# A change to a kernel

A Trainium2 kernel in raw Bass. Each change is traced through the code before it is run; then its result is given, and at the end why.

## The inputs

From the reference program:

~~~python
D_MODEL = 1024
BATCH = 1
SEQ = 256
DEPTH = 1
D_MIX = D_MODEL
ATT_HEADS = 8
ATT_KV_HEADS = 2
ATT_HEAD_DIM = D_MIX // 16
ATT_WIDTH = ATT_HEADS * ATT_HEAD_DIM
ATT_KV_WIDTH = ATT_KV_HEADS * ATT_HEAD_DIM
WINDOW = 128
MLSTM_HEADS = 4
MLSTM_WIDTH = D_MIX - ATT_WIDTH
MLSTM_HEAD_DIM = MLSTM_WIDTH // MLSTM_HEADS
MLSTM_CHUNK = 64
QK_CONV_WIDTH = 4
IN_COLS = ATT_WIDTH + 2 * ATT_KV_WIDTH + 4 * MLSTM_WIDTH + 2 * MLSTM_HEADS
X_HEADS = 4
X_HEAD_DIM = D_MODEL // X_HEADS
MEM_LEN = 256
D_FF = 2816
FFN_CONV_WIDTH = 3
RMS_EPS = 1e-6
NEG_BIG = -1e30
DEPTH_2 = 2
N_MIXERS = 4
LN_EPS = 1e-5
NEG_INF = -1e30
BIG = 1e9
D_FF_2 = -(-8 * D_MODEL // (3 * 256)) * 256
CONV_WIDTH = 31
NSA_HEAD_DIM = 64
NSA_HEADS = D_MODEL // NSA_HEAD_DIM
NSA_KV_GROUPS = 4
NSA_CMP_BLOCK = 32
NSA_CMP_STRIDE = 16
NSA_SLC_BLOCK = 64
NSA_TOP_N = 16
NSA_LOCAL_BLOCKS = 2
NSA_WINDOW = 512
NSA_Q_CHUNK = 32
ROPE_THETA = 500000.0
ROPE_DIMS = NSA_HEAD_DIM // 4
S5_GROUP = 16
S5_STATE = 64
def setup_inputs(seed=0):
    out = dict(first_inputs(seed))
    for name, value in second_inputs(seed + 1).items():
        if name != "x":
            out[name + "_2"] = value
    return out
def setup_inputs(seed=0):
    import zlib
    import numpy as np
    out = dict(_drawn_inputs(seed))
    spreads = {}
    factors = {'norm_mix_g': 5.297,
     'conv_qk_b': 8.0,
     'attn_sinks': 2.783,
     'norm_xattn_g': 8.0,
     'norm_mem_g': 8.0,
     'norm_ffn_g': 3.213,
     'conv_ffn_b': 4.577,
     'norm_mix_2': 3.796,
     'norm_ffn_2': 3.145,
     'conv_b_in_2': 3.833,
     'conv_ln_g_2': 3.6,
     'conv_ln_b_2': 4.326,
     'nsa_q_gain_2': 8.0,
     'nsa_k_gain_2': 8.0,
     'nsa_cmp_pos_2': 35.148,
     'nsa_cmp_b1_2': 27.48}
    for name, (base, spread) in spreads.items():
        noise = np.random.default_rng([zlib.crc32(name.encode()), seed]).standard_normal(out[name].shape)
        drawn = base * np.exp(spread * noise) if base else spread * noise
        out[name] = jnp.asarray(drawn.astype(out[name].dtype))
    for name, factor in factors.items():
        out[name] = (out[name] * factor).astype(out[name].dtype)
    return out
~~~

## The kernel

This version passes the check below. Parts that the changes do not touch are left out, as marked.

~~~python
from contextlib import ExitStack
import numpy as np
import concourse.bass as bass
from concourse import mybir
F32 = mybir.dt.float32
F32R = mybir.dt.float32r
BF16 = mybir.dt.bfloat16
I32 = mybir.dt.int32
ACT = mybir.ActivationFunctionType
ALU = mybir.AluOpType
AX = mybir.AxisListType
P = 128
D = 1024
T = 256
KT = D // P
NT = T // P
HALF = 64
ATT_HEADS, ATT_KV, ATT_DIM = 8, 2, 64
ATT_W = ATT_HEADS * ATT_DIM
WINDOW = 128
ML_HEADS, ML_DIM = 4, 128
ML_W = ML_HEADS * ML_DIM
QK_TAPS = 4
X_HEADS, X_DIM = 4, 256
FF = 2816
# ... lines 26 to 33 stand in the diff
N_CMP = (T - CMP_BLOCK) // CMP_STRIDE + 1
CMP_W = 16
# ... lines 36 to 49 left out
VECS = [
# ... lines 51 to 57 stand in the diff
VEC_AT = {}
VEC_N = 0
for _name, _n in VECS:
# ... lines 61 to 67 stand in the diff
    at, n = {}, 0
# ... lines 69 to 74 left out
WEIGHTS = {
    "w_gates": (KT, GATE_COLS), "w_in": (KT, PAIR), "w_out": (KT, PAIR), "wq_x": (KT, PAIR),
    "wkv_x": (KT, PAIR), "wo_x": (KT, PAIR), "w_up": (KT, PAIR), "w_down": (FT_PART, P),
    "ffn_in_0": (KT, PAIR), "ffn_out_0": (FT_PART, P), "ffn_in_1": (KT, PAIR), "ffn_out_1": (FT_PART, P),
# ... lines 79 to 85 stand in the diff
    + [("w_up", i) for i in range(FT)] + [("w_down", i) for i in range(2 * KT)]
    + [("conv_in", i) for i in range(8)] + [("conv_out", i) for i in range(4)]
# ... lines 88 to 116 left out
def unit_tables():
    at, released, low, halves, dve, pool = {}, [], [], 0, 0, 0
# ... lines 119 to 145 left out
UNIT_AT, UNIT_RELEASED, UNIT_LOW = unit_tables()
# ... lines 147 to 149 left out
SWA_VALUES = [5, 6, 6, 7]
# ... lines 151 to 153 left out
CROSS_VALUES = [3, 5, 3, 5]
# ... lines 155 to 163 left out
def running(counts):
# ... lines 165 to 167 left out
        out.append(total)
# ... lines 169 to 175 stand in the diff
gates_done gate_forget gate_log gate_softplus gate_scanned gate_a gate_turned gate_cols
swa_scored swa_top swa_exp swa_scaled swa_turned swa_pt_act swa_pt_dve swa_valued swa_hi swa_lo
mqk_conv mqk_tanh mqk_done mo_tanh mo_done
ml_exponent ml_qk ml_end ml_exp ml_end_exp ml_score ml_summed ml_abs ml_out ml_hi ml_lo
x_scored x_top x_exp x_scaled x_turned x_pt x_valued x_hi x_lo
# ... lines 181 to 187 stand in the diff
cmp_zero cmp_pos nsa_zero cmp_clear cmp_first cmp_tanh_in cmp_tanh cmp_hidden cmp_second cmp_kept
# ... lines 189 to 191 left out
class Steps:
    def __init__(self, sem):
        self.sem, self.n = sem, 0
    def add(self, instruction):
        self.n += 1
        return instruction.then_inc(self.sem, 1)
def build(nc, dram, out_dram):
    ctx = ExitStack()
    with ctx:
        def sb(name, width, dt=F32, scope=ctx):
            return scope.enter_context(nc.sbuf_tensor(name, [P, width], dt))
        S = {n: ctx.enter_context(nc.semaphore(n)) for n in SIGNALS}
        raw_ring = sb("raw_ring", RAW_SLOTS * UNIT)
        high_ring = sb("high_ring", SPLIT_SLOTS * UNIT, F32R)
        low_ring = sb("low_ring", SPLIT_SLOTS * UNIT, F32R)
        x = sb("x", KT * T)
        squares = sb("squares", KT * T)
# ... lines 209 to 215 stand in the diff
        pos_i = rope_cos[:, :].bitcast(I32)
        norm_diag = sb("norm_diag", NT * P)
        scale_rows = sb("scale_rows", T)[:, :]
        banks = [ctx.enter_context(nc.psum_tensor(f"bank{i}", [P, BANK], F32)) for i in range(8)]
# ... lines 220 to 223 left out
        def vec(name, i=0, n=1):
            return vecs[:, VEC_AT[name] + i:VEC_AT[name] + i + n]
        def const(name):
            table, at = (c32, C32_AT) if name in C32_AT else (c16, C16_AT)
            a, n = at[name]
            return table[:, a:a + n]
# ... lines 230 to 243 left out
        col_a, col_b, col_c, col_d, token_scale = (column(NT) for _ in range(5))
# ... lines 245 to 247 left out
        kv_scope, mix_scope = ExitStack(), ExitStack()
# ... lines 249 to 258 left out
        mqk = sb("mqk", 8 * T, F32, mix_scope)
        mqkt = tiles(mqk, 8)
# ... lines 261 to 267 stand in the diff
        swa_pt = vc[:, 2 * BANK:4 * BANK]
        wide = T + P
        expw, scw = ([gate_rows[:, (2 * i + j) * wide:(2 * i + j + 1) * wide] for i in range(2)] for j in range(2))
# ... lines 271 to 294 left out
        conf_scope = ExitStack()
        U_PAD = CONV_TAPS - 1
        u = sb("u", KT * (U_PAD + T), F32, conf_scope)[:, :].rearrange("p (k t) -> p k t", k=KT)
        conv, conv_th, conv_spare = (sb(n, w, F32, conf_scope)[:, :] for n, w in
# ... lines 299 to 311 stand in the diff
        q, kz, vz = nsa_buf("q", KT * T), nsa_buf("k", 2 * 2 * 2 * T), nsa_buf("v", NT * 2 * 2 * 2 * P)
        nsa_small = nsa_buf("small", SMALL)
        csrc = [nsa_buf("compress0", 3 * T), squares[:, 5 * T:8 * T]]
        o = Operand("nsa_o", KT, nsa_scope)
# ... lines 316 to 322 stand in the diff
        qt = tiles(q)
        kzt = kz.rearrange("p (b g r t) -> p b g r t", b=2, g=2, r=2)
        vzt = vz.rearrange("p (k b r g d) -> p k b r g d", k=NT, b=2, r=2, g=2)
# ... lines 326 to 340 left out
        def unit_view(ring, slot, name):
            kt, cols = WEIGHTS[name]
# ... lines 343 to 358 left out
        def two(p):
            return slice(2 * p, 2 * p + 2)
        def kept(eng, name, n):
            who, value = LINEAR_READ[LINEAR_AT[name, n]]
            eng.wait_ge(S["lin_read_" + who], value)
        def sync_program(sp):
            def load(n):
                name, i = ORDER[n]
                if n >= RAW_SLOTS:
                    by_dve, by_pool = UNIT_LOW[n - RAW_SLOTS]
                    sp.wait_ge(S["weights_lo"], by_dve)
                    if shared_with_pool(n - RAW_SLOTS):
                        sp.wait_ge(S["weights_lo_pool"], by_pool)
                s = n % RAW_SLOTS
                sp.dma_start(unit_view(raw_ring, s, name), dram[name][i]).then_inc(S[f"slot{s}_in"], 16)
            sp.dma_start(vecs[:, :], dram["vecs"]).then_inc(S["vecs_in"], 16)
            load(0)
            for i in range(4):
                cols = slice(2 * i * T, 2 * (i + 1) * T)
                sp.dma_start(x[:, cols], dram["x"][:, cols]).then_inc(S[f"x{i}_in"], 16)
# ... lines 379 to 385 stand in the diff
            sp.dma_start(pos_i, dram["positions"]).then_inc(S["positions_in"], 16)
            for n in range(RAW_SLOTS, len(ORDER)):
                load(n)
            for i in range(4):
                kept(sp, "down2", i)
                cols = slice(2 * i * T, 2 * (i + 1) * T)
                sp.dma_start(out_dram[:, cols], x[:, cols]).then_inc(S["stored"], 16)
            sp.wait_ge(S["stored"], 64)
        def tensor_program(pe):
            waited = set()
            def mm(out, lhs, rhs, start, stop):
                return pe.matmul(out, lhs, rhs, start=start, stop=stop, skip_group_check=True)
# ... lines 398 to 449 left out
            def ones_sums(bank, src, k0, first, stop):
                m = None
                for k in range(2):
                    for t in range(NT):
                        m = mm(bank[:, t:t + 1], src[:, k0 + k, t * P:(t + 1) * P], const("ones")[:, 0:1],
                               first and k == 0 and t == 0, stop and k == 1)
                return m
            def spread(bank, at):
                mm(bank[:, at:at + P], const("ones"), norm_diag[:, 0:P], True, True)
                return mm(bank[:, at + P:at + 2 * P], const("ones"), norm_diag[:, P:2 * P], True, True)
# ... lines 460 to 471 left out
            def swa_scores(n):
                t, g = SWA[n]
                half, keys = slice(g * HALF, (g + 1) * HALF), (t + 1) * P
# ... lines 475 to 523 left out
            def mlstm_scores(hd):
                pick = const("pick")[G, hd * P:(hd + 1) * P]
                ex, qk, em = banks[3], banks[4], banks[5]
                if hd == 0:
                    pe.wait_ge(S["gate_scanned"], 2)
                    pe.wait_ge(S["swa_pt_act"], 4)
                    pe.wait_ge(S["swa_pt_dve"], 2)
# ... lines 531 to 539 stand in the diff
                qt_, kt_ = mqkt[:, hd, :], mqkt[:, 4 + hd, :]
                mm(qk[:, 0:T], kt_[:, 0:P], qt_, True, True)
# ... lines 542 to 548 stand in the diff
                pe.wait_ge(S["ml_score"], hd + 1)
                if hd == 0:
                    kept(pe, "mv1", 1)
# ... lines 552 to 624 left out
            def twice_rows():
                pe.wait_ge(S["twice_diag"], 2)
                spread(banks[3], 0).then_inc(S["twice_spread"], 1)
# ... lines 628 to 662 stand in the diff
                m.then_inc(S["conv_squares_summed"], 1)
                pe.wait_ge(S["conv_root_diag"], 2)
                spread(banks[2], T).then_inc(S["conv_root_spread"], 1)
# ... lines 666 to 668 left out
                unit = UNIT_AT["conv_out", 0]
# ... lines 670 to 681 left out
            def rot_spread(r):
                ex, bank = spares[r % 4], banks[4 + r % 2]
# ... lines 684 to 689 left out
            def rot_turn(r):
# ... lines 691 to 694 left out
                mm(bank[:, :], const("rotate"), raws[r % 4], True, True).then_inc(S["rot_turned"], 1)
            def compress_first(c):
# ... lines 697 to 701 left out
                if c == 1:
                    pe.wait_ge(S["norm_rows"], 6)
                    kept(pe, "nsa_in", 1)
                    pe.wait_ge(S["w1_in"], 16)
                else:
                    pe.wait_ge(S["rot_done"], 1)
                    pe.wait_ge(S["cmp_kept"], 1)
                    pe.wait_ge(S["w1_in"], 32)
                for l in range(CMP_BLOCK):
                    m = mm(view, w[:, l, :], s3[:, :, l:l + span:CMP_STRIDE], l == 0, l == CMP_BLOCK - 1)
# ... lines 712 to 717 stand in the diff
                else:
                    pe.wait_ge(S["cmp_hidden"], 2)
                    m = mm(banks[2][:, T:T + 2 * N_CMP].rearrange("p (g n) -> p g n", g=2), w2[:, 0:P], hid_v[:, :, 0:N_CMP], True, True)
# ... lines 721 to 779 left out
            def nsa_project():
                unit, split = UNIT_AT["nsa_out", 0], [None, None]
# ... lines 782 to 798 left out
            def nsa():
                unit = UNIT_AT["nsa_in", 0]
# ... lines 801 to 849 left out
            for k in range(KT):
                ready(k)
# ... lines 852 to 858 stand in the diff
                m = mm3(lin_bank("ak", 0)[:, 0:T], (hi[:, k, 0:P], lo[:, k, 0:P]), (h.hi[:, k, :], h.lo[:, k, :]),
# ... lines 860 to 889 left out
            unit = UNIT_AT["wkv_x", 0]
# ... lines 891 to 928 left out
        def vector_program(dve):
            step = Steps(S["dve_step"])
            def last_step():
                dve.wait_ge(step.sem, step.n)
            def low(n):
                hi, lo = unit_split(n)
                raw = unit_raw(n)
                for i, ks in enumerate(unit_halves(n)):
                    if i == 1 and shared_with_pool(n):
                        continue
                    dve.wait_ge(S["weights_hi"], 2 * n + i + 1)
                    dve.tensor_tensor(lo[:, ks, :], raw[:, ks, :], hi[:, ks, :], ALU.subtract).then_inc(S["weights_lo"], 1)
# ... lines 941 to 955 left out
            def diagonals(col, sem):
                for t in range(NT):
                    dve.tensor_scalar(norm_diag[:, t * P:(t + 1) * P], const("ident"), col[:, t:t + 1], None,
                                      ALU.mult).then_inc(sem, 1)
# ... lines 960 to 976 left out
            def gate_sums():
# ... lines 978 to 980 left out
                dve.tensor_tensor(gi, banks[7][G, 0:T], scale_rows[G, :], ALU.mult).then_inc(S["gate_forget"], 1)
                dve.wait_ge(S["gate_forget"], 2)
                dve.tensor_scalar(gf, gf, vec("b_f")[G, :], None, ALU.add).then_inc(S["gate_log"], 1)
                step.add(dve.tensor_scalar(gi, gi, vec("b_i")[G, :], None, ALU.add))
                step.add(dve.memset(gneg, 1.0))
            def gate_scans():
# ... lines 987 to 991 left out
                dve.tensor_tensor(ga, gi, gb_, ALU.subtract).then_inc(S["gate_a"], 1)
                dve.wait_ge(S["gate_a"], 1)
                step.add(dve.memset(gz, 0.0))
# ... lines 995 to 1002 stand in the diff
                dve.tensor_copy(a_cols, banks[2][:, 0:NT * ML_HEADS]).then_inc(S["gate_cols"], 1)
            def conv_qk(n):
# ... lines 1005 to 1010 left out
                for i in range(QK_TAPS):
                    for c in range(2):
                        src, w = r[:, c, i:i + T], vec("conv_qk_w", i * KT + 2 * n + c)
                        if i == 0:
                            step.add(dve.tensor_scalar(y[:, c, :], src, w, vec("conv_qk_b", 2 * n + c), ALU.mult, ALU.add))
                        else:
                            dve.wait_ge(step.sem, marks[c])
                            tap = dve.scalar_tensor_tensor(out=y[:, c, :], in0=src, scalar=w, in1=y[:, c, :],
# ... lines 1019 to 1021 left out
                            else:
                                tap.then_inc(S["mqk_conv"], 1)
# ... lines 1024 to 1028 left out
            def out_gate(n):
                dst = mo[:, 2 * n * T:2 * (n + 1) * T]
# ... lines 1031 to 1066 left out
            def swa_low(n):
                t, g = SWA[n]
                rows, ts = slice(g * HALF, (g + 1) * HALF), slice(t * P, (t + 1) * P)
# ... lines 1070 to 1099 left out
                    step.add(dve.tensor_scalar(posf, posf, const("inv_freq"), None, ALU.mult))
# ... lines 1101 to 1205 left out
            def twice_scale():
# ... lines 1207 to 1218 left out
                dve.reciprocal(col_b, col_a).then_inc(S["twice_inverse"], 1)
# ... lines 1220 to 1229 left out
            def rescale_x():
                dve.wait_ge(S["twice_squared"], 4)
                for k in range(KT):
                    dve.scalar_tensor_tensor(out=xt[:, k, :], in0=xt[:, k, :], scalar=vec("norm_final_g", k),
                                             in1=banks[3][:, 0:T], op0=ALU.mult, op1=ALU.mult).then_inc(S["x_rescaled"], 1)
# ... lines 1235 to 1253 stand in the diff
                    if n > 0:
                        dve.wait_ge(S["conv_u"], n)
# ... lines 1256 to 1259 left out
                for c in range(2):
                    k = 2 * i + c
                    dve.wait_ge(S["conv_gate"], k + 1)
                    dve.scalar_tensor_tensor(out=u[:, k, U_PAD:], in0=conv_spare[:, c * T:(c + 1) * T],
# ... lines 1264 to 1276 stand in the diff
                dve.reciprocal(col_b, col_a).then_inc(S["conv_inverse"], 1)
                dve.wait_ge(S["conv_root"], 1)
# ... lines 1279 to 1285 stand in the diff
                    if p >= 1:
                        dve.wait_ge(S["conv_hi"], p)
                        dve.tensor_tensor(conv_act.lo[:, two(p - 1), :], convt[:, two(p - 1), :],
                                          conv_act.hi[:, two(p - 1), :], ALU.subtract).then_inc(S["conv_lo"], 1)
# ... lines 1290 to 1307 stand in the diff
                    add_to_x("conv_out", n)
# ... lines 1309 to 1313 left out
            def rot_scale(r):
                s_a, s_b, s_c = rot_cols[r]
                ex = spares[r % 4]
# ... lines 1317 to 1321 left out
                dve.tensor_copy(ex.rearrange("p (a d) -> p a d", a=8),
                                s_c.unsqueeze(2).broadcast_to([P, 8, HALF])).then_inc(S["rot_spread_in"], 1)
# ... lines 1324 to 1329 left out
            def rot_add(r):
                raw, rot, shape = raws[r % 4], spares[r % 4], [P, 2, T]
# ... lines 1332 to 1340 left out
                if rot_dst[r] is None:
                    dve.wait_ge(S["nsa_zero"], 2)
                    for g in range(2):
                        half = slice(g * HALF, (g + 1) * HALF)
# ... lines 1345 to 1348 left out
            def compress_first(c):
# ... lines 1350 to 1368 left out
                for g in range(2):
                    half, shape = slice(g * HALF, (g + 1) * HALF), [HALF, 2, NSA_R, N_CMP]
# ... lines 1371 to 1416 left out
                    step.add(dve.tensor_tensor(p, p, const("cmp_seen")[:, t * CMP_W:(t + 1) * CMP_W].unsqueeze(1).broadcast_to(
                        [P, heads, CMP_W]), ALU.mult))
# ... lines 1419 to 1435 left out
            def nsa():
                unit = UNIT_AT["nsa_in", 0]
# ... lines 1438 to 1494 left out
            low(0)
            for p in range(KT // 2):
# ... lines 1497 to 1503 stand in the diff
            bank = arrived("ak", 0)
# ... lines 1505 to 1597 left out
        def gpsimd_program(pool):
            step = Steps(S["pool_step"])
            def low_second_half(n):
                hi, lo = unit_split(n)
                raw, ks = unit_raw(n), unit_halves(n)[1]
                pool.wait_ge(S["weights_hi"], 2 * n + 2)
                pool.tensor_tensor(lo[:, ks, :], raw[:, ks, :], hi[:, ks, :], ALU.subtract).then_inc(S["weights_lo_pool"], 1)
            def norm_total(i):
                total = squares[:, 0:2 * T]
                pool.wait_ge(S["norm_squared"], 4 * i + 2)
                pool.tensor_tensor(total, total, squares[:, 2 * T:4 * T], ALU.add).then_inc(S["norm_added"], 1)
# ... lines 1609 to 1632 stand in the diff
                for c in range(2):
                    pool.memset(csrc[c][:, 2 * T:3 * T], 0.0).then_inc(S["cmp_zero"], 1)
                    pool.wait_ge(S["cmp_zero"], c + 1)
                    pool.tensor_copy(csrc[c][:, 2 * T:2 * T + CMP_BLOCK],
                                     vec("cmp_pos", c * CMP_BLOCK, CMP_BLOCK)).then_inc(S["cmp_pos"], 1)
# ... lines 1638 to 1646 left out
            for n in range(12, 20):
# ... lines 1648 to 1659 stand in the diff
            compress_positions()
            norm_total(6)
        def scalar_program(act):
            step = Steps(S["act_step"])
            def last_step():
                act.wait_ge(step.sem, step.n)
            def high(n):
# ... lines 1667 to 1672 left out
                for ks in unit_halves(n):
                    act.activation(hi[:, ks, :], raw[:, ks, :], ACT.Copy).then_inc(S["weights_hi"], 1)
# ... lines 1675 to 1683 left out
            def load_sqrt():
                act.activation(warm, warm, ACT.Sqrt)
# ... lines 1686 to 1705 left out
            def tanh_mo(n):
                dst = mo[:, 2 * n * T:2 * (n + 1) * T]
# ... lines 1708 to 1759 left out
            def cross_exp(n):
# ... lines 1761 to 1765 left out
                for j in range(2):
                    m = act.activation(p[:, j, :], banks[CROSS_SCORES[n]][:, j * T:(j + 1) * T], ACT.Exp, bias=neg[:, j:j + 1],
                                       scale=X_DIM ** -0.5, accum_out=den[:, j:j + 1])
# ... lines 1769 to 1783 left out
            def ffn(f, s, after_add):
                w = ffns[f]
                norm_root(s)
                for n in range(FT):
# ... lines 1788 to 1797 left out
                    else:
                        kept(act, f"up{f}", n)
                        act.activation(w.hidden.hi[:, two(i), :], pairs_of(w.y[b]), ACT.Copy).then_inc(S[f"up{f}_hi"], 1)
# ... lines 1801 to 1813 left out
            def twice_pair(p):
# ... lines 1815 to 1817 left out
                for k in (2 * p, 2 * p + 1):
                    act.activation(h.hi[:, k, :], xt[:, k, :], ACT.Copy, scale=both_gains[:, k:k + 1]).then_inc(S["h_hi"], 1)
# ... lines 1820 to 1835 stand in the diff
                act.wait_ge(S["twice_inverse"], 2)
                act.activation(token_scale, col_b, ACT.Sqrt).then_inc(S["twice_root"], 1)
                for n in range(8):
                    high(unit + n + 3)
                    if n % 2 == 0:
                        kept(act, "conv_in", n)
# ... lines 1842 to 1854 stand in the diff
                    act.wait_ge(S["conv_scaled"], p + 1)
                    for k in (2 * p, 2 * p + 1):
                        act.activation(convt[:, k, :], convt[:, k, :], ACT.Silu, scale=vec("ln_g", k),
                                       bias=vec("ln_b", k)).then_inc(S["conv_silu"], 1)
                    act.wait_ge(S["conv_silu"], 2 * p + 2)
                    act.activation(conv_act.hi[:, two(p), :], convt[:, two(p), :], ACT.Copy).then_inc(S["conv_hi"], 1)
# ... lines 1861 to 1866 left out
            def load_w1(c):
                act.dma_start(w1, dram["cmp_w1"][c]).then_inc(S["w1_in"], 16)
# ... lines 1869 to 1881 left out
            def vsw_tile(v, t):
# ... lines 1883 to 1885 left out
                dst = vzt[:, t, v, :, :, :].rearrange("p r g d -> p r (g d)")
# ... lines 1887 to 1896 left out
            def nsa_exp(n):
# ... lines 1898 to 1907 left out
                for i in range(heads):
                    m = act.activation(p[:, i * keys:(i + 1) * keys], bank[:, i * keys:(i + 1) * keys], ACT.Exp, bias=neg[:, i:i + 1],
                                       scale=NSA_DIM ** -0.5, accum_out=den[:, i:i + 1])
                m.then_inc(S["n_exp"], 1)
            def nsa_turned(n):
# ... lines 1913 to 1916 left out
                act.activation(n_pt[n % 2][:, 0:width], banks[4 + n % 2][:, 0:width], ACT.Copy).then_inc(S["n_pt"], 1)
            def nsa_high(n):
# ... lines 1919 to 1923 left out
                act.activation(o.hi[:, hs, ts], banks[6 + b % 2][:, :].rearrange("p (h q) -> p h q", h=NSA_R),
                               ACT.Copy).then_inc(S["n_hi"], 1)
            def nsa():
# ... lines 1927 to 1932 stand in the diff
                    high(unit + n + 3)
# ... lines 1934 to 2082 left out
def constants():
# ... lines 2084 to 2090 left out
    pick = np.zeros((P, ML_HEADS, P), np.float32)
# ... lines 2092 to 2101 left out
            freq[b + o:b + o + ROPE_HALF, 0] = inv
# ... lines 2103 to 2108 stand in the diff
    distance = np.where((dist >= 0) & (dist < WINDOW), dist, 1e33)
    slopes = 2.0 ** (-8.0 * np.arange(1, ATT_HEADS + 1) / ATT_HEADS)
# ... lines 2111 to 2117 left out
def lay_out(a):
# ... lines 2119 to 2121 left out
    def cols(v, n):
        v = v.reshape(-1, n, P)
        return v.transpose(2, 0, 1).reshape(P, -1)
# ... lines 2125 to 2141 left out
    def both_groups(w):
        out = np.zeros(w.shape[:-2] + (P, P), w.dtype)
# ... lines 2144 to 2149 stand in the diff
    o3 = o2 + 2 * ML_W
# ... lines 2151 to 2166 left out
    w1 = both_groups(a["nsa_cmp_w1_2"][0].reshape(2, CMP_BLOCK, NSA_DIM, NSA_DIM))
    w1 = cont(w1.transpose(0, 2, 1, 3)).reshape(2, P, CMP_BLOCK * P)
    w2 = cont(both_groups(a["nsa_cmp_w2_2"][0]).transpose(1, 0, 2)).reshape(P, 2 * P)
    v = {
        "norm_mix_g": cols(a["norm_mix_g"], KT), "conv_qk_w": cols(a["conv_qk_w"], KT),
        "conv_qk_b": cols(a["conv_qk_b"], KT), "norm_xattn_g": cols(a["norm_xattn_g"], KT),
        "norm_mem_g": cols(a["norm_mem_g"], KT), "norm_ffn_g": cols(a["norm_ffn_g"], KT),
# ... lines 2174 to 2180 stand in the diff
        "cmp_pos": twice(a["nsa_cmp_pos_2"][0].reshape(2 * CMP_BLOCK, NSA_DIM).T),
# ... lines 2182 to 2185 left out
    return {
# ... lines 2187 to 2196 left out
        "conv_in": units(gated(np.concatenate([a["conv_w_in_2"][0][:, D:], a["conv_w_in_2"][0][:, :D]], 1))),
# ... lines 2198 to 2204 stand in the diff
    import concourse.bacc as bacc
# ... lines 2206 to 2208 left out
    dram = {n: nc.dram_tensor("in_" + n, v.shape, mybir.dt.from_np(v.dtype), kind="ExternalInput").ap()
# ... lines 2210 to 2214 left out
~~~

## The check

Each version is built for the chip and then run in the instruction-level simulator with its race detector on. The run must end, and the outputs must be finite and agree with the reference within bounds. A version can fail by a data race, a semaphore race, a deadlock, NaN or inf, wrong values, a read of memory that it has not written, or a refusal by the build. The simulator fills memory that was never written with NaN and refuses most reads of bytes that still belong to an earlier tile. The race detector takes semaphore waits and drains, with what follows from them, as order. Queue order serves between TensorE's matmuls and transposes, except in the row-tile case below; on another engine it does not order a compute instruction's write after an earlier compute instruction's read, whatever the distance. It also counts as data races, when nothing orders them, two engines on one PSUM bank and 32-partition quadrant, reads included; two matmuls from different row tiles of one tiling mode into one bank and quadrant; and two Pool instructions in which different Q7 cores both read or both write the same 16 partitions, the cores being counted from each operand's start partition. A wait on an engine's compute instruction covers its earlier compute instructions. Most reads of SBUF or PSUM bytes last written under another tensor's name are refused, padding included.

## Change 1, to the kernel above

~~~diff
--- before.py
+++ after.py
@@ -26,8 +26,10 @@
 FT = FF // P
 FFN_TAPS = 3
 CONV_TAPS = 31
-CONV_PE_LAST = 20
-CONV_PE, CONV_POOL = 12, 4
+CONV_DELAYS = 12
+CONV_PE = 2 * CONV_DELAYS - 1
+CONV_BLOCKS = D // HALF
+CONV_RING = 5
 NSA_HEADS, NSA_GROUPS, NSA_DIM = 16, 4, 64
 NSA_R = NSA_HEADS // NSA_GROUPS
 CMP_BLOCK, CMP_STRIDE = 32, 16
@@ -51,7 +53,7 @@
     ("norm_mix_g", KT), ("conv_qk_w", QK_TAPS * KT), ("conv_qk_b", KT), ("norm_xattn_g", KT),
     ("norm_mem_g", KT), ("norm_ffn_g", KT), ("conv_ffn_w", FFN_TAPS * FT), ("conv_ffn_b", FT),
     ("norm_final_g", KT), ("norm_mix_2", 2 * KT), ("norm_ffn_2", 2 * KT), ("conv_b_in", 2 * KT),
-    ("conv_w_dw", CONV_TAPS * KT), ("conv_b_dw", KT), ("ln_g", KT), ("ln_b", KT),
+    ("conv_w_dw", (CONV_TAPS - CONV_PE) * KT), ("conv_b_dw", KT), ("ln_g", KT), ("ln_b", KT),
     ("q_gain", 1), ("k_gain", 3), ("cmp_b1", 2), ("cmp_pos", 2 * CMP_BLOCK), ("b_i", 1), ("b_f", 1),
     ("sinks", ATT_HEADS),
 ]
@@ -61,7 +63,7 @@
     VEC_AT[_name] = VEC_N
     VEC_N += _n
 C32 = [("ident", P), ("ones", P), ("half_cols", 2), ("rotate", P), ("pick", ML_HEADS * P),
-       ("cmp_seen", NT * CMP_W), ("inv_freq", 1), ("head_rows", NSA_R)]
+       ("cmp_seen", NT * CMP_W), ("inv_freq", 1), ("head_rows", NSA_R), ("ones_d", P), ("fold", HALF)]
 C16 = [("ident16", P), ("distance", 2 * P), ("slopes", ATT_HEADS * P), ("causal", P),
        ("causal_t", P), ("cmp_mask", NT * CMP_W)]
 def columns(table):
@@ -79,7 +81,7 @@
     "conv_in": (KT, PAIR), "conv_out": (KT, PAIR), "nsa_in": (KT, PAIR), "nsa_gates": (KT, 3 * NSA_HEADS),
     "nsa_out": (KT, PAIR),
 }
-POOL_SHARE = ("w_in", "wkv_x", "conv_in")
+POOL_SHARE = ("w_in", "wkv_x")
 ORDER = (
     [("w_gates", 0)] + [("w_in", i) for i in range(11)] + [("wkv_x", i) for i in range(8)]
     + [("w_out", i) for i in range(4)] + [("wq_x", i) for i in range(4)] + [("wo_x", i) for i in range(4)]
@@ -169,7 +171,7 @@
     return out
 SWA_BANKS = running([1, 1, 2, 2])
 SIGNALS = """
-vecs_in consts_in positions_in mem_in x0_in x1_in x2_in x3_in slot0_in slot1_in slot2_in slot3_in w1_in stored
+vecs_in consts_in positions_in mem_in x0_in x1_in x2_in x3_in slot0_in slot1_in slot2_in slot3_in w1_in w2_in toep_in stored
 weights_hi weights_lo weights_lo_pool half_done lin_done lin_read_dve lin_read_act
 dve_step act_step pool_step warm_set
 h_hi h_lo norm_squared norm_added norm_summed norm_inverse norm_root norm_diag norm_spread norm_rows x_rescaled
@@ -181,7 +183,7 @@
 rope_angle rope_done
 up0_pre up0_silu up0_hi up0_lo up1_silu up1_hi up1_lo up2_silu up2_hi up2_lo
 twice_gain twice_squared twice_summed twice_inverse twice_root twice_diag twice_spread twice_rows
-conv_gate conv_u conv_diag conv_pe conv_pool conv_out_of conv_done conv_sums conv_mean_diag conv_mean
+conv_gate conv_u conv_phases conv_toep conv_pe conv_done conv_mean
 conv_centred conv_squared conv_squares_summed conv_inverse conv_root conv_root_diag conv_root_spread
 conv_scaled conv_silu conv_hi conv_lo
 rot_squared rot_summed rot_inverse rot_root rot_spread_in rot_spread rot_normed rot_turned rot_sin rot_done
@@ -209,7 +211,6 @@
         vecs = sb("vecs", VEC_N)
         c32 = sb("c32", C32_N)
         c16 = sb("c16", C16_N, BF16)
-        w2 = sb("w2", 2 * P)
         small = sb("small", SMALL)
         rope_cos = sb("rope_cos", T)
         rope_sin = sb("rope_sin", T)
@@ -261,7 +262,7 @@
         mv = sb("mv", NT * ML_W, F32, mix_scope)
         mo = sb("mo", 4 * T, F32, mix_scope)
         gate_rows = sb("gate_rows", 7 * T, F32, mix_scope)
-        gm2 = sb("gm2", 2 * T, F32, mix_scope)
+        gm_end = sb("gm_end", T, F32, mix_scope)
         G = slice(0, ML_HEADS)
         gi, gf, gb_, ga, gmx, gz, gneg = (gate_rows[G, i * T:(i + 1) * T] for i in range(7))
         swa_p = [kc[:, 0:2 * BANK], kc[:, 2 * BANK:4 * BANK], vc[:, 0:2 * BANK]]
@@ -299,13 +300,10 @@
                                      (("conv", KT * T), ("conv_th", 2 * T), ("conv_spare", 2 * T)))
         convt = tiles(conv)
         conv_act = Operand("conv_act", KT, conf_scope)
-        diag_ring = [sb(f"conv_diag{i}", CONV_PE_LAST * P, F32, conf_scope) for i in range(2)]
-        pool_tap = sb("conv_pool_tap", T, F32, conf_scope)[:, :]
-        pool_acc = [sb(f"conv_pool{i}", T, F32, conf_scope)[:, :] for i in range(2)]
+        phases = sb("conv_phases", CONV_BLOCKS * (T + U_PAD) // 2, F32, conf_scope)[:, :].rearrange("p (b t) -> p b t", b=CONV_BLOCKS)
+        toep_cols = sb("conv_toep_cols", CONV_BLOCKS * 2 * CONV_DELAYS, F32, conf_scope)
+        toep_ring = [sb(f"conv_toep{i}", CONV_DELAYS * P, F32, conf_scope) for i in range(CONV_RING)]
         conf_scope.close()
-        def pe_taps(k):
-            return CONV_PE if k < KT - 2 else CONV_PE_LAST
-        TAPS_BEFORE = [sum(pe_taps(j) for j in range(k)) for k in range(KT + 1)]
         nsa_scope = ExitStack()
         def nsa_buf(name, width):
             return sb("nsa_" + name, width, F32, nsa_scope)[:, :]
@@ -316,7 +314,7 @@
         work = nsa_buf("work", 16 * T)
         raws, spares = ([work[:, (2 * i + j) * 2 * T:(2 * i + j + 1) * 2 * T] for i in range(4)] for j in range(2))
         hid, kcmp = nsa_buf("hid", 2 * 16), nsa_buf("kcmp", 2 * 2 * CMP_W)
-        w1 = nsa_buf("w1", CMP_BLOCK * P)
+        w1, w2 = nsa_buf("w1", CMP_BLOCK * P), nsa_buf("w2", 2 * P)
         n_p = [w1[:, i * BANK:(i + 1) * BANK] for i in range(3)]
         n_pt = [w1[:, i * BANK:(i + 1) * BANK] for i in range(3, 5)]
         vcmp, hid_wide = squares[:, 0:4 * T], squares[:, 4 * T:5 * T]
@@ -379,7 +377,6 @@
             load(1)
             sp.dma_start(c32[:, :], dram["c32"]).then_inc(S["consts_in"], 16)
             sp.dma_start(c16[:, :], dram["c16"]).then_inc(S["consts_in"], 16)
-            sp.dma_start(w2[:, :], dram["cmp_w2"]).then_inc(S["consts_in"], 16)
             load(2)
             load(3)
             sp.dma_start(mem, dram["mem"]).then_inc(S["mem_in"], 16)
@@ -531,9 +528,9 @@
                     pe.wait_ge(S["mqk_done"], 4)
                 else:
                     pe.wait_ge(S["ml_exp"], 2 * hd)
-                mm(ex[:, 0:T], pick, gm2[G, 0:T], True, False)
+                mm(ex[:, 0:T], pick, rope_sin[G, 0:T], True, False)
                 mm(ex[:, 0:P], const("ident16"), const("causal_t"), False, True)
-                mm(ex[:, T:wide], pick, gm2[G, P:T], False, False)
+                mm(ex[:, T:wide], pick, rope_sin[G, P:T], False, False)
                 mm(ex[:, T:wide], const("ident16"), const("causal_t"), False, True).then_inc(S["ml_exponent"], 1)
                 if hd > 0:
                     pe.wait_ge(S["ml_score"], hd)
@@ -542,7 +539,7 @@
                 mm(qk[:, T:wide], kt_[:, P:T], qt_[:, P:T], True, True).then_inc(S["ml_qk"], 1)
                 if hd > 0:
                     pe.wait_ge(S["ml_end_exp"], hd)
-                mm(em[:, 0:T], pick, gm2[G, T:2 * T], True, True).then_inc(S["ml_end"], 1)
+                mm(em[:, 0:T], pick, gm_end[G, :], True, True).then_inc(S["ml_end"], 1)
             def mlstm_sums(hd):
                 b = hd % 2
                 num, den = banks[6], banks[7]
@@ -628,35 +625,36 @@
                 pe.wait_ge(S["twice_diag"], 4)
                 spread(banks[2], T).then_inc(S["twice_spread"], 1)
             def convolve(k):
-                bank, ring = banks[5 + k % 3], diag_ring[k % 2]
-                n_pe = pe_taps(k)
-                pe.wait_ge(S["conv_u"], k + 2 - k % 2)
+                bank = banks[5 + k % 3]
+                pe.wait_ge(S["conv_phases"], k + 1)
                 if k >= 3:
-                    pe.wait_ge(S["conv_out_of"], k - 2)
-                for i in range(n_pe):
-                    pe.wait_ge(S["conv_diag"], TAPS_BEFORE[k] + i + 1)
-                    m = mm(bank[:, 0:T], ring[:, i * P:(i + 1) * P], u[:, k, i:i + T], i == 0, i == n_pe - 1)
-                m.then_inc(S["conv_pe"], 1)
-            def conv_sums(p):
-                pe.wait_ge(S["conv_done"], 2 * p + 2)
-                m = ones_sums(banks[4], convt, 2 * p, p == 0, p == KT // 2 - 1)
-                if p == KT // 2 - 1:
-                    m.then_inc(S["conv_sums"], 1)
+                    pe.wait_ge(S["conv_done"], k - 2)
+                for half in range(2):
+                    b = 2 * k + half
+                    toep, out = toep_ring[b % CONV_RING], bank[:, half * P:(half + 1) * P]
+                    pe.wait_ge(S["conv_toep"], b + 1)
+                    for d in range(CONV_DELAYS):
+                        m = mm(out, toep[:, d * P:(d + 1) * P], phases[:, b, d:d + P], d == 0, d == CONV_DELAYS - 1)
+                    m.then_inc(S["conv_pe"], 1)
+            def conv_mean(k):
+                pe.wait_ge(S["conv_done"], k + 1)
+                m = mm(banks[4][:, 0:T], const("ones_d"), convt[:, k, :], k == 0, k == KT - 1)
+                if k == KT - 1:
+                    m.then_inc(S["conv_mean"], 1)
             def conformer():
                 unit = UNIT_AT["conv_in", 0]
                 for n in range(8):
                     pair("conv_in", n, unit + n, h, h_ready(4) if n == 0 else None,
                          twice_sums if n == 0 else None, twice_rows if n == 0 else None)
-                    if n >= 5 and n % 2 == 1:
-                        conv_sums((n - 5) // 2)
+                    if n >= 3:
+                        conv_mean(n - 3)
                     if n >= 2:
                         convolve(n - 2)
                 convolve(6)
-                conv_sums(2)
+                conv_mean(5)
                 convolve(7)
-                conv_sums(3)
-                pe.wait_ge(S["conv_mean_diag"], 2)
-                spread(banks[3], 0).then_inc(S["conv_mean"], 1)
+                conv_mean(6)
+                conv_mean(7)
                 for p in range(KT // 2):
                     pe.wait_ge(S["conv_squared"], p + 1)
                     m = ones_sums(banks[2], tiles(squares), 2 * p, p == 0, p == KT // 2 - 1)
@@ -712,6 +710,7 @@
                 m.then_inc(S["cmp_first"], 1)
             def compress_second(c):
                 if c == 1:
+                    pe.wait_ge(S["w2_in"], 16)
                     pe.wait_ge(S["cmp_hidden"], 1)
                     for pr in range(2):
                         m = mm(banks[2][:, T + pr * P:T + (pr + 1) * P], hid_wide[:, pr * P:(pr + 1) * P], w2[:, P:2 * P], True, True)
@@ -852,7 +851,7 @@
                 m = mm3(banks[7][0:GATE_COLS, 0:T], (hi[:, k, :], lo[:, k, :]), (h.hi[:, k, :], h.lo[:, k, :]),
                         k == 0, k == KT - 1)
             m.then_inc(S["gates_done"], 1)
-            pe.wait_ge(S["consts_in"], 48)
+            pe.wait_ge(S["consts_in"], 32)
             norm_sums(0)()
             hi, lo = weights(1)
             for k in range(KT):
@@ -995,8 +994,8 @@
                 last_step()
                 step.add(dve.tensor_tensor_scan(gmx, ga, gz, 0.0, ALU.max, ALU.max))
                 last_step()
-                dve.tensor_scalar(gm2[G, 0:T], gmx, -1.0, None, ALU.mult).then_inc(S["gate_scanned"], 1)
-                dve.scalar_tensor_tensor(out=gm2[G, T:2 * T], in0=gb_, scalar=-1.0, in1=gmx, op0=ALU.mult,
+                dve.tensor_scalar(rope_sin[G, 0:T], gmx, -1.0, None, ALU.mult).then_inc(S["gate_scanned"], 1)
+                dve.scalar_tensor_tensor(out=gm_end[G, :], in0=gb_, scalar=-1.0, in1=gmx, op0=ALU.mult,
                                          op1=ALU.subtract).then_inc(S["gate_scanned"], 1)
             def gate_columns():
                 dve.wait_ge(S["gate_turned"], 1)
@@ -1235,19 +1234,23 @@
             def conv_taps(k):
                 acc = convt[:, k, :]
                 dve.wait_ge(S["conv_u"], k + 2 - k % 2)
-                for tap in range(pe_taps(k) + CONV_POOL, CONV_TAPS):
-                    w, src = vec("conv_w_dw", tap * KT + k), u[:, k, tap:tap + T]
-                    if tap == pe_taps(k) + CONV_POOL:
+                for tap in range(CONV_PE, CONV_TAPS):
+                    w, src = vec("conv_w_dw", (tap - CONV_PE) * KT + k), u[:, k, tap:tap + T]
+                    if tap == CONV_PE:
                         step.add(dve.tensor_scalar(acc, src, w, vec("conv_b_dw", k), ALU.mult, ALU.add))
                     else:
                         last_step()
                         step.add(dve.scalar_tensor_tensor(out=acc, in0=src, scalar=w, in1=acc, op0=ALU.mult, op1=ALU.add))
-                last_step()
-                dve.wait_ge(S["conv_pe"], k + 1)
-                dve.tensor_tensor(acc, acc, banks[5 + k % 3][:, 0:T], ALU.add).then_inc(S["conv_out_of"], 1)
-                dve.wait_ge(S["conv_out_of"], k + 1)
-                dve.wait_ge(S["conv_pool"], k + 1)
-                dve.tensor_tensor(acc, acc, pool_acc[k % 2], ALU.add).then_inc(S["conv_done"], 1)
+            def conv_add(k):
+                last_step()
+                for half in range(2):
+                    rows = slice(half * HALF, (half + 1) * HALF)
+                    dve.wait_ge(S["conv_pe"], 2 * k + half + 1)
+                    for phase in range(2):
+                        src = banks[5 + k % 3][phase * HALF:(phase + 1) * HALF, half * P:(half + 1) * P]
+                        dst = convt[rows, k, phase:T:2]
+                        m = dve.tensor_tensor(dst, src, dst, ALU.add)
+                m.then_inc(S["conv_done"], 1)
             def conv_in(n):
                 i = n // 2
                 if n % 2 == 0:
@@ -1264,13 +1267,10 @@
                                              scalar=vec("conv_b_in", k), in1=conv_th[:, c * T:(c + 1) * T],
                                              op0=ALU.add, op1=ALU.mult).then_inc(S["conv_u"], 1)
             def conv_norm():
-                dve.wait_ge(S["conv_sums"], 1)
-                step.add(dve.tensor_scalar(col_a, banks[4][:, 0:NT], 1.0 / D, None, ALU.mult))
-                last_step()
-                diagonals(col_a, S["conv_mean_diag"])
+                mean_pair = banks[4][:, 0:T].unsqueeze(1).broadcast_to([P, 2, T])
                 dve.wait_ge(S["conv_mean"], 1)
-                for k in range(KT):
-                    dve.tensor_tensor(convt[:, k, :], convt[:, k, :], banks[3][:, 0:T], ALU.subtract).then_inc(S["conv_centred"], 1)
+                for p in range(KT // 2):
+                    dve.tensor_tensor(convt[:, two(p), :], convt[:, two(p), :], mean_pair, ALU.subtract).then_inc(S["conv_centred"], 1)
                 dve.wait_ge(S["conv_squares_summed"], 1)
                 step.add(dve.tensor_scalar(col_a, banks[2][:, 0:NT], 1.0 / D, LN_EPS, ALU.mult, ALU.add))
                 last_step()
@@ -1279,7 +1279,7 @@
                 diagonals(col_c, S["conv_root_diag"])
                 root_pair = banks[2][:, T:2 * T].unsqueeze(1).broadcast_to([P, 2, T])
                 dve.wait_ge(S["conv_root_spread"], 1)
-                dve.wait_ge(S["conv_centred"], KT)
+                dve.wait_ge(S["conv_centred"], KT // 2)
                 for p in range(KT // 2 + 1):
                     if p < KT // 2:
                         dve.tensor_tensor(convt[:, two(p), :], convt[:, two(p), :], root_pair, ALU.mult).then_inc(S["conv_scaled"], 1)
@@ -1290,18 +1290,22 @@
             def conformer():
                 unit = UNIT_AT["conv_in", 0]
                 step.add(dve.memset(u[:, :, 0:U_PAD], 0.0))
+                step.add(dve.memset(phases[:, :, 0:U_PAD // 2], 0.0))
                 for n in range(8):
                     if n == 0:
                         twice_scale()
                         twice_rows()
                     conv_in(n)
+                    low(unit + n + 3)
                     if n >= 2:
                         conv_taps(n - 2)
-                    low(unit + n + 3)
+                        conv_add(n - 2)
                     if n == 0:
                         rescale_x()
                 conv_taps(6)
+                conv_add(6)
                 conv_taps(7)
+                conv_add(7)
                 conv_norm()
                 dve.wait_ge(S["x_rescaled"], KT)
                 for n in range(4):
@@ -1497,7 +1501,7 @@
                 norm_low(0, xt, gain_of("norm_mix_g"), p)
             low(1)
             low(2)
-            dve.wait_ge(S["consts_in"], 48)
+            dve.wait_ge(S["consts_in"], 32)
             norm_scale(0)
             low(3)
             norm_rows(0)
@@ -1609,24 +1613,17 @@
                 pool.wait_ge(S["norm_squared"], 4 * i + 3)
                 pool.wait_ge(S["norm_added"], 2 * i + 1)
                 pool.tensor_tensor(total, total, squares[:, 4 * T:6 * T], ALU.add).then_inc(S["norm_added"], 1)
-            def conv_taps(k):
-                n_pe, acc = pe_taps(k), pool_acc[k % 2]
-                pool.wait_ge(S["conv_u"], k + 2 - k % 2)
-                if k >= 2:
-                    pool.wait_ge(S["conv_done"], k - 1)
-                for i, tap in enumerate(range(n_pe, n_pe + CONV_POOL)):
-                    w, src = vec("conv_w_dw", tap * KT + k), u[:, k, tap:tap + T]
-                    if i == 0:
-                        step.add(pool.tensor_scalar(acc, src, w, None, ALU.mult))
-                        continue
-                    pool.wait_ge(step.sem, step.n)
-                    step.add(pool.tensor_scalar(pool_tap, src, w, None, ALU.mult))
-                    pool.wait_ge(step.sem, step.n)
-                    added = pool.tensor_tensor(acc, acc, pool_tap, ALU.add)
-                    if i < CONV_POOL - 1:
-                        step.add(added)
-                    else:
-                        added.then_inc(S["conv_pool"], 1)
+            def conv_toeplitz(b):
+                if b == 0:
+                    kept(pool, "down0", 3)
+                    pool.wait_ge(S["toep_in"], 16)
+                if b >= CONV_RING:
+                    pool.wait_ge(S["conv_pe"], b - CONV_RING + 1)
+                n = 2 * CONV_DELAYS
+                shape = [P, n, HALF]
+                pool.tensor_tensor(toep_ring[b % CONV_RING][:, :].rearrange("p (d c) -> p d c", d=n),
+                                   const("fold").unsqueeze(1).broadcast_to(shape),
+                                   toep_cols[:, b * n:(b + 1) * n].unsqueeze(2).broadcast_to(shape), ALU.mult).then_inc(S["conv_toep"], 1)
             def compress_positions():
                 pool.wait_ge(S["norm_summed"], 6)
                 pool.memset(hid_wide, 0.0).then_inc(S["cmp_clear"], 1)
@@ -1648,12 +1645,8 @@
                 low_second_half(n)
             norm_total(2)
             norm_total(3)
-            for n in range(8):
-                low_second_half(UNIT_AT["conv_in", n])
-                if n >= 5:
-                    conv_taps(n - 5)
-            for k in range(3, KT):
-                conv_taps(k)
+            for b in range(CONV_BLOCKS):
+                conv_toeplitz(b)
             norm_total(4)
             norm_total(5)
             nsa_zeros()
@@ -1820,16 +1813,17 @@
                 act.activation(tiles(squares)[:, two(p), :], xt[:, two(p), :], ACT.Square).then_inc(S["twice_squared"], 1)
                 if p == KT // 2 - 1:
                     load_sqrt()
-            def conv_diagonals(k):
-                ring = diag_ring[k % 2]
-                if k >= 2:
-                    act.wait_ge(S["conv_pe"], k - 1)
-                for i in range(pe_taps(k)):
-                    act.activation(ring[:, i * P:(i + 1) * P], const("ident"), ACT.Copy,
-                                   scale=vec("conv_w_dw", i * KT + k)).then_inc(S["conv_diag"], 1)
+            def conv_phases(k):
+                for half in range(2):
+                    rows = slice(half * HALF, (half + 1) * HALF)
+                    act.wait_ge(S["conv_u"], k + 1)
+                    for phase in range(2):
+                        m = act.activation(phases[phase * HALF:(phase + 1) * HALF, 2 * k + half, U_PAD // 2:],
+                                           u[rows, k, U_PAD + phase:U_PAD + T:2], ACT.Copy)
+                m.then_inc(S["conv_phases"], 1)
             def conformer():
                 unit = UNIT_AT["conv_in", 0]
-                conv_diagonals(0)
+                act.dma_start(toep_cols[:, :], dram["conv_toep"]).then_inc(S["toep_in"], 16)
                 high(unit + 2)
                 act.wait_ge(S["twice_inverse"], 1)
                 act.activation(col_c, col_b, ACT.Sqrt).then_inc(S["twice_root"], 1)
@@ -1842,13 +1836,13 @@
                         for c in range(2):
                             g = conv_th[:, c * T:(c + 1) * T]
                             act.activation(g, g, ACT.Sigmoid, bias=vec("conv_b_in", KT + n + c)).then_inc(S["conv_gate"], 1)
-                    if n >= 2:
-                        conv_diagonals(n - 1)
-                conv_diagonals(7)
+                    if n % 2 == 1:
+                        conv_phases(n - 1)
+                        conv_phases(n)
+                load_sqrt()
                 for p in range(KT // 2):
-                    act.wait_ge(S["conv_centred"], 2 * p + 2)
+                    act.wait_ge(S["conv_centred"], p + 1)
                     act.activation(tiles(squares)[:, two(p), :], convt[:, two(p), :], ACT.Square).then_inc(S["conv_squared"], 1)
-                load_sqrt()
                 act.wait_ge(S["conv_inverse"], 1)
                 act.activation(col_c, col_b, ACT.Sqrt).then_inc(S["conv_root"], 1)
                 for p in range(KT // 2):
@@ -1927,6 +1921,7 @@
                 unit = UNIT_AT["nsa_in", 0]
                 act.wait_ge(S["h_lo"], 7 * KT)
                 load_w1(1)
+                act.dma_start(w2, dram["cmp_w2"]).then_inc(S["w2_in"], 16)
                 high(unit + 2)
                 norm_root(5)
                 for n in range(8):
@@ -2103,6 +2098,7 @@
     f = {"ident": np.eye(P), "ones": np.ones((P, P)),
          "half_cols": np.stack([i < HALF, i >= HALF], 1), "rotate": rotate,
          "pick": pick.reshape(P, -1), "cmp_seen": seen.reshape(P, -1), "inv_freq": freq,
+         "ones_d": np.full((P, P), 1.0 / D), "fold": i[:, None] % HALF == np.arange(HALF)[None, :],
          "head_rows": i[:, None] // CMP_W % NSA_R == np.arange(NSA_R)[None, :]}
     c32 = np.concatenate([f[n].astype(np.float32) for n, _ in C32], 1)
     dist = i[:, None] + WINDOW - np.arange(2 * P)[None, :]
@@ -2144,6 +2140,15 @@
         out[..., 0:HALF, 0:HALF] = w
         out[..., HALF:P, HALF:P] = w
         return out
+    def toeplitz(w):
+        out = np.zeros((2, HALF, CONV_BLOCKS, CONV_DELAYS, 2), w.dtype)
+        for d in range(CONV_DELAYS):
+            for phase in range(2):
+                for to in range(2):
+                    tap = 2 * d + phase - to
+                    if 0 <= tap < CONV_PE:
+                        out[phase, :, :, d, to] = w[tap].reshape(CONV_BLOCKS, HALF).T
+        return out.reshape(P, -1)
     w_in = a["w_in"][0]
     o1 = ATT_W + ATT_KV * ATT_DIM
     o2 = o1 + ATT_KV * ATT_DIM
@@ -2174,7 +2179,7 @@
         "conv_ffn_w": cols(a["conv_ffn_w"], FT), "conv_ffn_b": cols(a["conv_ffn_b"], FT),
         "norm_final_g": cols(a["norm_final_g"], KT), "norm_mix_2": cols(a["norm_mix_2"], KT),
         "norm_ffn_2": cols(a["norm_ffn_2"], KT), "conv_b_in": cols(a["conv_b_in_2"], KT),
-        "conv_w_dw": cols(a["conv_w_dw_2"], KT), "conv_b_dw": cols(a["conv_b_dw_2"], KT),
+        "conv_w_dw": cols(a["conv_w_dw_2"][..., CONV_PE:, :], KT), "conv_b_dw": cols(a["conv_b_dw_2"], KT),
         "ln_g": cols(a["conv_ln_g_2"], KT), "ln_b": cols(a["conv_ln_b_2"], KT),
         "q_gain": twice(a["nsa_q_gain_2"][0])[:, None], "k_gain": twice(a["nsa_k_gain_2"][0].T),
         "cmp_b1": twice(a["nsa_cmp_b1_2"][0].T),
@@ -2198,7 +2203,7 @@
         "conv_out": units(a["conv_w_out_2"][0]),
         "nsa_in": units(nsa_in),
         "nsa_gates": units(nsa[:, qd + 6 * 256:], 3 * NSA_HEADS),
-        "cmp_w1": w1,
+        "cmp_w1": w1, "conv_toep": toeplitz(a["conv_w_dw_2"].reshape(CONV_TAPS, D)),
         "nsa_out": units(a["nsa_w_out_2"][0][nsa_order]),
     }
 def kernel(**inputs):
~~~

### Trace

1. Hunks in order.
- Constants: `CONV_DELAYS = 12`, `CONV_PE = 23`, `CONV_BLOCKS = 16`, `CONV_RING = 5`.
- `conv_w_dw` shrinks to 8 taps. `C32` gains `ones_d` and `fold`. `POOL_SHARE` loses `conv_in`.
- Signals: `w2_in`, `toep_in`, `conv_phases`, `conv_toep` are new; `conv_diag`, `conv_pool`, `conv_out_of`, `conv_sums`, `conv_mean_diag` go.
- `w2` moves to the nsa scope. `gm2` becomes `gm_end` plus `rope_sin[G]`.
- Conformer buffers: `phases` [128, 16, 143], `toep_cols` [128, 384], five `toep_ring` buffers of 1536.
- sync: the `w2` load goes, and the `consts_in` waits of PE and DVE drop to 32.
- PE: mLSTM reads of the renamed rows, `convolve` in two halves on banks 5 to 7, `conv_mean` on bank 4, a `w2_in` wait.
- DVE: the gate outputs, 8 taps, `conv_add`, pairwise centring, a second memset, `low` moved earlier.
- Pool: `conv_toeplitz` replaces its taps and `low_second_half`.
- ACT: `conv_phases` replaces diagonals, `load_sqrt` moves, DMAs for `toep_cols` and `w2`.
- Host: `toeplitz`, `fold`, `ones_d`, sliced taps.

2. Is the Toeplitz arithmetic right? Phase row `phase*64+c`, column j holds padded sample 2j+phase: ACT writes column 15+m from `u[..., 30+phase+2m]`. Output row `to*64+c`, column j sums over d and phase at padded index 2(j+d)+phase = 2j+to+tap, with `tap = 2 * d + phase - to`. For to=0, taps 0..22 survive and 23 is dropped. For to=1, -1 is dropped and 0..22 survive. DVE takes 23..30. The last slice is `phases[:, b, 11:139]`, inside 143. The arithmetic closes.

3. Does the ring layout match? Host column b*24+2d+to; Pool writes block 2d+to of 64 columns as `fold` times that scalar, so `toep[:, d*P:(d+1)*P]` holds to=0 then to=1. `w[tap].reshape(16, 64).T` is [c, b], and channel 64b+c is tile k=b//2, half b%2. `conv_add` sends rows `phase*64..` to `convt[rows, k, phase:T:2]`. They agree. The slice `[..., CONV_PE:, :]` needs taps on the second-last axis; that array's shape is not printed.

4. Are the `phases` pads seen by PE? DVE's memset precedes the `conv_u` increments. ACT waits `conv_u >= k+1` and increments `conv_phases`, on which PE waits. A wait covers DVE's earlier instructions, so this is ordered.

5. Is the Toeplitz ring reused safely? For b=5, Pool waits `conv_pe >= 1`, the completion of block 0; for b=15 it waits 11, block 10, same slot 0. `conv_pe` rises once per half, so the counts match. Block 0 first waits on `kept(pool, "down0", 3)` and `toep_in` 16. The earlier users of those addresses lie in left-out lines.

6. Can the loops block? DVE at n=2 runs `conv_in(2)`, `low`, then `conv_add(0)` on `conv_pe` 1 and 2. PE's `convolve(0)` at n=2 needs `conv_phases` 1, given by ACT at n=1 after `conv_u` 1 and 2. At n=7, `conv_mean(4)` needs `conv_done` 5, from `conv_add(4)` at DVE's n=6. At the end, `convolve(7)` needs `conv_done` 5. No cycle appears in the printed waits.

7. Who uses bank 5+k%3 at one time? PE per half:
`pe.wait_ge(S["conv_toep"], b + 1)`, twelve matmuls into `bank[:, half * P:(half + 1) * P]`, then `m.then_inc(S["conv_pe"], 1)`.
DVE per half: `dve.wait_ge(S["conv_pe"], 2 * k + half + 1)`, then reads of that half's columns over partitions 0..63 and 64..127.
Take k=0: after block 0, `conv_pe` = 1. PE goes on to block 1 in bank 5 columns 128..255, waiting only on `conv_toep >= 2`. DVE passes at 1 and reads bank 5 columns 0..127. Both columns lie in one 2 KiB bank, and the matmuls write all four quadrants.

8. Does anything else order them? Try k=7, bank 6, where DVE has no `low` between. DVE: `conv_add(6)`, `conv_taps(7)` waiting `conv_u >= 8`, `last_step()`, then `conv_pe >= 15`. Block 15 gives the 16th increment. PE's block 15 waits only `conv_toep >= 16`; Pool's block 15 waits `conv_pe >= 11`. Nothing makes PE's second half wait for DVE's first read, and nothing makes that read wait for the 16th increment. The same gap recurs at k=3: bank 5 again, `conv_done >= 1` covers only the old tile. The PSUM page of the Trainium skill says a TensorE write and a VectorE read in one bank and quadrant collide even at disjoint columns. The previous code waited for the whole tile. This is a bank conflict on every tile.

9. Does the second half's `start` spoil the first? By the Trainium skill's PSUM page it clears bits, not data, and the first group has ended. The values survive; the conflict is the fault.

10. Are the operands of `conv_add` legal? It takes one PSUM and one SBUF input, 64 partitions starting at 0 or 64, with in-place fp32 output. The two phases touch different columns, and the preceding `last_step()` covers the taps. The operands close.

11. Does the new mean path hold? PE waits `conv_done >= k+1`, accumulates in bank 4 and increments once at k=7; DVE waits `conv_mean` before reading. ACT's squares wait `conv_centred >= p+1`, now one per pair, and `KT // 2` matches the later wait. Sound.

12. Is `rope_sin` free for the gate rows? The row write feeds `gate_scanned` 2, on which PE waits. The rope table's own write stands in left-out lines, so its order against the last mLSTM matmul is not visible.

13. `w2`: ACT's DMA gives `w2_in` 16 and PE waits for it at c=1. The compress order with c=1 first is implied by its `cmp_kept` wait on c=0. `consts_in` now has two DMAs, 32, and both printed waits agree.

14. Weighing: the arithmetic, counts and ring hold. The unordered pair of step 8, DVE reading half 0 while PE may write half 1 of the same bank, exists for all eight tiles and is independent of hidden lines at k=7. Hidden uses of `rope_sin` and the conformer's addresses are only possible faults. The forecast is a data race of the PSUM bank kind.

Verdict before the run: it fails with a data race (chance of passing: 4 in 100).

### Result

The version failed with a data race.

~~~text
PsumBankConflict: PSUM bank conflict (core 0): DVE READ(bank5) and the earlier PE WRITE(bank5) both use PSUM bank 5, partitions 0-31, and nothing orders them: the earlier instruction is PE instruction #3520 and engine DVE is only synchronized with PE instructions through #3508.
Prior Instruction I-4258 :  PE Matmult out=[dt.float32@bank5_set+128:[[512, 128], [1, 128]]] in=[dt.float32@conv_phases_set+154:[[2288, 128], [1, 128]], dt.float32@conv_toep1_set+1408:[[1536, 128], [1, 128]]] start_tensor_calc=False stop_tensor_calc=True tile_size=(128, 128) tile_position=(0, 0)  update:S[conv_pe]++1
Current Instruction I-10672 : DVE TensorTensor wait:S[conv_pe]>=1 out=[dt.float32@conv_set:[[2048, 64], [2, 128]]] in=[dt.float32@bank5_set:[[512, 64], [1, 128]], dt.float32@conv_set:[[2048, 64], [2, 128]]] op=AluOpType.add 
~~~

## Trying a fix

Step 7 found it: the message's DVE read of bank 5 waits for `conv_pe` 1, PE #3508 by inference, while #3520 ends block 1 at column 128, twelve matmuls later. The repair is one wait for `2 * k + 2`, before both halves of every tile.

~~~diff
--- before.py
+++ after.py
@@ -1244,7 +1244,7 @@
             def conv_add(k):
                 last_step()
+                dve.wait_ge(S["conv_pe"], 2 * k + 2)
                 for half in range(2):
                     rows = slice(half * HALF, (half + 1) * HALF)
-                    dve.wait_ge(S["conv_pe"], 2 * k + half + 1)
                     for phase in range(2):
                         src = banks[5 + k % 3][phase * HALF:(phase + 1) * HALF, half * P:(half + 1) * P]
~~~

Both halves are complete before DVE reads the bank, and `conv_done` already keeps tile k+3 out until the adds end. The higher count cannot block: block 2k+1 needs phases of tile k and `conv_toep` 2k+2, for which Pool needs at most `conv_pe` 2k-3. No space changes. The remaining risk is a second fault later in the run, such as in the mean path, the reused ring slots or the `w2` load; passing is likely. Chance of passing: 84 in 100.

The patched version passed the check.

The run confirms that one wait for the whole tile, ahead of both halves, orders DVE's reads of banks 5 to 7 after all of that tile's matmuls; the patched version was not run on a chip. The patch cures the fault. It gives up the overlap of DVE's first-half adds with PE's second half, which cannot be kept while both halves share a bank and its quadrants. No other printed place needs mending.

## Why change 1 failed

The rule is bank × quadrant, not address. It stands in the check's text, and the Trainium skill's page "PSUM — Partial Sum Buffer" measures it on trn2. Before the change `conv_pe` rose once per tile and DVE waited for `k + 1`, so no read met a half-written tile.

A chip would be harmed by an overlap: that page reports status 1004 and mostly wrong data for the colliding reader. This kernel on a chip: not run.

The trace in hindsight. Step 7 decided it, and step 8 rightly ruled out another order.

One detail in step 6 is false: "given by ACT at n=1 after `conv_u` 1 and 2". `conv_phases(0)` waits for `conv_u` at 1 only and then raises `conv_phases` to 1; the value 2 is awaited by `conv_phases(1)`. The conclusion of no cycle stands.

The patched version settles, for the simulator, the doubts left on hidden lines: the tap array's axes in step 3, the earlier users of the ring's addresses in step 5, and `rope_sin` in step 12. It is also consistent with the order of c=1 before c=0 that step 13 inferred.

To carry over. When a tile's single completion signal is split into one per part, check whether the parts share a PSUM bank and quadrant. If they do, a read or write on another engine released by the first part's signal conflicts with the matmuls of the next part, even at disjoint columns, unless something else orders the two.
